# A change to a kernel

A Trainium2 kernel in raw Bass. Each change is traced through the code before it is run; then its result is given, and at the end why.

## The inputs

From the reference program:

~~~python
D_MODEL = 1024
BATCH = 1
SEQ = 1024
DEPTH = 2
DEC_BATCH = 8
DEC_SEQ = 8
PAST_LEN = 2048
PAGE_SIZE = 128
F32 = jnp.float32
N_EVEN = (DEPTH + 1) // 2
N_ODD = DEPTH // 2
GLA_HEADS = 4
GLA_DK = 64
GLA_DV = 128
GLA_GATE_RANK = 16
GLA_TAU = 16.0
GLA_CHUNK = 16
DSA_HEADS = 8
DSA_KV_HEADS = 2
DSA_GROUP = DSA_HEADS // DSA_KV_HEADS
HEAD_DIM = 64
IDX_HEADS = 8
IDX_DIM = 64
DSA_TOPK = 256
DSA_QBLOCK = 128
SWA_HEADS = 16
SWA_KV_HEADS = 4
SWA_GROUP = SWA_HEADS // SWA_KV_HEADS
WINDOW = 128
ROPE_THETA = 150000.0
D_FF = -(-8 * D_MODEL // (3 * 256)) * 256
ALPHA = (2.0 * DEPTH) ** 0.25
BETA = (8.0 * DEPTH) ** -0.25
LN_EPS = 1e-5
RMS_EPS = 1e-6
EVEN_COLS = (GLA_HEADS * GLA_DK, GLA_HEADS * GLA_DK, GLA_HEADS * GLA_DV, GLA_HEADS * GLA_DV, GLA_GATE_RANK,
             DSA_HEADS * HEAD_DIM, DSA_KV_HEADS * HEAD_DIM, DSA_KV_HEADS * HEAD_DIM,
             IDX_HEADS * IDX_DIM, IDX_DIM, IDX_HEADS)
EVEN_MIX = GLA_HEADS * GLA_DV + DSA_HEADS * HEAD_DIM
def setup_inputs(seed: int = 0) -> dict:
    key = jax.random.key(seed)
    ks = iter(jax.random.split(key, 32))
    nrm = lambda shape, scale: jax.random.normal(next(ks), shape, F32) * scale
    n_pages = PAST_LEN // PAGE_SIZE
    n_used = DEC_BATCH * n_pages
    n_pool = n_used + (n_used + 3) // 4
    perm = jax.random.permutation(next(ks), n_pool)
    page_table = perm[:n_used].reshape(DEC_BATCH, n_pages).astype(jnp.int32)
    return {
        "x_prompt": nrm((BATCH, SEQ, D_MODEL), 1.0),
        "x_sample": nrm((DEC_BATCH, DEC_SEQ, D_MODEL), 1.0),
        "cache_k": nrm((N_EVEN, n_pool, PAGE_SIZE, DSA_KV_HEADS, HEAD_DIM), 1.0),
        "cache_v": nrm((N_EVEN, n_pool, PAGE_SIZE, DSA_KV_HEADS, HEAD_DIM), 1.0),
        "cache_idx": nrm((N_EVEN, n_pool, PAGE_SIZE, IDX_DIM), 1.0),
        "state_gla": nrm((N_EVEN, DEC_BATCH, GLA_HEADS, GLA_DK, GLA_DV), 1.0),
        "state_swa_k": nrm((N_ODD, DEC_BATCH, WINDOW, SWA_KV_HEADS, HEAD_DIM), 1.0),
        "state_swa_v": nrm((N_ODD, DEC_BATCH, WINDOW, SWA_KV_HEADS, HEAD_DIM), 1.0),
        "page_table": page_table,
        "w_in_even": nrm((N_EVEN, D_MODEL, sum(EVEN_COLS)), D_MODEL ** -0.5),
        "gla_gate_w2": nrm((N_EVEN, GLA_GATE_RANK, GLA_HEADS * GLA_DK), GLA_GATE_RANK ** -0.5),
        "gla_gate_b": nrm((N_EVEN, GLA_HEADS * GLA_DK), 0.1),
        "gla_norm_g": 1.0 + nrm((N_EVEN, GLA_DV), 0.02),
        "w_out_even": nrm((N_EVEN, EVEN_MIX, D_MODEL), EVEN_MIX ** -0.5 * BETA),
        "w_in_odd": nrm((N_ODD, D_MODEL, sum(ODD_COLS)), D_MODEL ** -0.5),
        "swa_sinks": nrm((N_ODD, SWA_HEADS), 1.0),
        "w_out_odd": nrm((N_ODD, ODD_MIX, D_MODEL), ODD_MIX ** -0.5 * BETA),
        "ffn_w_gu": nrm((DEPTH, D_MODEL, 2 * D_FF), D_MODEL ** -0.5),
        "ffn_w_down": nrm((DEPTH, D_FF, D_MODEL), D_FF ** -0.5 * BETA),
        "ln_g": 1.0 + nrm((DEPTH, 2, D_MODEL), 0.02),
        "ln_b": nrm((DEPTH, 2, D_MODEL), 0.02),
    }
def setup_inputs(seed=0):
    import zlib
    import numpy as np
    out = dict(_drawn_inputs(seed))
    spreads = {}
    factors = {'gla_norm_g': 31.054,
     'swa_sinks': 8.0,
     'cache_k': 4.07,
     'cache_v': 3.288,
     'cache_idx': 3.466}
    for name, (base, spread) in spreads.items():
        noise = np.random.default_rng([zlib.crc32(name.encode()), seed]).standard_normal(out[name].shape)
        drawn = base * np.exp(spread * noise) if base else spread * noise
        out[name] = __import__('jax').numpy.asarray(drawn.astype(out[name].dtype))
    for name, factor in factors.items():
        out[name] = (out[name] * factor).astype(out[name].dtype)
    return out
~~~

## The kernel

This version passes the check below. Parts that the changes do not touch are left out, as marked.

~~~python
from contextlib import ExitStack
import math
import concourse.bass as bass
from concourse import mybir
ALU = mybir.AluOpType
ACT = mybir.ActivationFunctionType
AX_X = mybir.AxisListType.X
F32 = mybir.dt.float32
F32R = mybir.dt.float32r
BF16 = mybir.dt.bfloat16
I32 = mybir.dt.int32
U8 = mybir.dt.uint8
P = 128
D = 1024
KD = D // P
SEQ, DEC_BATCH, DEC_SEQ = 1024, 8, 8
NS = DEC_BATCH * DEC_SEQ
NT = SEQ // P
NTOK = SEQ + NS
TILES = NT + 1
ALPHA = 4.0 ** 0.25
LN_EPS, RMS_EPS = 1e-5, 1e-6
GLA_H, DK, DV, TAU = 4, 64, 128, 16.0
# ... lines 24 to 26 left out
C_GQ, C_GK, C_GV, C_GR, C_GG, C_IK, C_IW, C_DK, C_DV, C_DQ, C_IQ, C_END = (
# ... lines 28 to 47 left out
        at = [eng.value_load(pages[0:1, bass.ds(g * group + (b * PAGES + r), 1)], min_val=0, max_val=n_pool - 1) for r in range(group)]
# ... lines 49 to 71 left out
    def link(ins):
        count[0] += 1
        ins.then_inc(sem, 1)
        eng.wait_ge(sem, count[0])
# ... lines 76 to 79 left out
        ins = nc.vector.tensor_scalar(junk[g], x, cand[:, g:g + 1].bitcast(F32), None, ALU.is_ge, ALU.add, accum_out=cnt[:, g:g + 1])
    link(ins)
    link(nc.vector.tensor_scalar(flip[:, :], cnt[:, :], float(TOPK), -1.0 if b == SIGN_BIT else float(1 << b), ALU.is_lt, ALU.mult))
    link(nc.vector.scalar_tensor_tensor(out=cand[:, :], in0=flip[:, :], scalar=(1 << b) >> 1, in1=cand[:, :],
                                        op0=ALU.bitwise_xor, op1=ALU.bitwise_xor))
# ... lines 85 to 87 left out
    link(nc.vector.tensor_scalar(below, x, thr, None, ALU.is_lt, ALU.add, accum_out=num))
    link(nc.vector.tensor_tensor_scan(count, ones.to_broadcast([P, n]), equal, 0.0, ALU.mult, ALU.add))
    link(nc.vector.scalar_tensor_tensor(out=num, in0=num, scalar=float(TOPK - n), in1=count[:, n - 1:n], op0=ALU.add, op1=ALU.add))
    link(nc.vector.scalar_tensor_tensor(out=equal, in0=count, scalar=num, in1=equal, op0=ALU.is_gt, op1=ALU.mult))
def even_in(nc, st, A, C, O, x_tile, H, Hs):
    dq = halved([by_group(W_DQ)])
    PROJ = [(C_IQ, [(0, W_IQ, NP)]), (C_IQ + NP, [(0, W_IQ + NP, NP)]),
            (C_GG, [(0, W_GG, 16), (C_IK - C_GG, W_IK, 64), (C_IK + 64 - C_GG, W_IK, 72)]),
            (C_GQ, [(0, W_GQ, NP)]), (C_GK, [(0, W_GK, NP)]), (C_GV, [(0, W_GV, NP)]), (C_GV + NP, [(0, W_GV + NP, NP)]),
            (C_GR, [(0, W_GR, NP)]), (C_GR + NP, [(0, W_GR + NP, NP)]),
            (C_DQ, dq[0]), (C_DQ + NP, dq[1]), (C_DK, [(0, W_DK, NP)])]
    NCH, NB, CW, ND, NL = len(PROJ), (TILES + 1) // 2, 9, NT // 2, 8
# ... lines 100 to 108 left out
    for i in range(NT):
        for l in range(NL):
# ... lines 111 to 117 left out
    NB2, NQ = DEC_BATCH // 2, 4
# ... lines 119 to 122 left out
    with ExitStack() as ctx:
# ... lines 124 to 129 left out
        w2, ng = sb("w2", [17, 256]), sb("ng", [P, DV])
        lev, bsel = sb("lev", [P, NL, P], U8), sb("bsel", [NS, 8])
        ps = ctx.enter_context(nc.psum_tensor("ine_ps", [P, 8, 512], F32))
# ... lines 133 to 233 left out
        with ExitStack() as early, nc.Block() as block:
# ... lines 235 to 237 left out
            pages = isb("pages", [1, DEC_BATCH * PAGES], I32)
# ... lines 239 to 252 left out
            ix_in = [isem(f"pages{b}") for b in range(DEC_BATCH)]
# ... lines 254 to 269 left out
            def _(sp):
# ... lines 271 to 277 left out
                for dst, src in ((w2[0:16, :], A["gla_gate_w2"][0]), (w2[16:17, :], A["gla_gate_b"]), (ng[:, :], bcast_rows(A["gla_norm_g"], DV)),
# ... lines 279 to 326 left out
            def _(pe):
                I64 = st.ident[0:NS, 0:NS]
                for i in range(TILES):
                    r = rows(i)
                    pe.wait_ge(x_in[i % 2], 16 * (i // 2 + 1))
                    for h in range(2):
# ... lines 333 to 335 left out
                        for k in range(4):
                            kk = 4 * h + k
                            last = nc.tensor.transpose(ps[:, j % 8, k * P:k * P + r],
                                                       xbuf[0:r, i % 2, kk * P:(kk + 1) * P], st.ident[0:r, 0:r])
# ... lines 340 to 351 left out
                def page_transposes(m):
# ... lines 353 to 360 left out
                    for j in range(4):
                        last = nc.tensor.transpose(work[:, j * P:(j + 1) * P],
                                                   index_slot(p)[:, 4 * c + j, :, :].rearrange("p f d -> p (f d)"), st.ident[:, :])
# ... lines 364 to 493 left out
        gsb = lambda n, s, d=F32: ctx.enter_context(nc.sbuf_tensor(f"gla_{n}", s, d))
        gsem = lambda n: st.sem(f"gla_{n}")
        S = gsb("S", [P, 2, DV])
        SS = stage[:, :, :, :].rearrange("p a b c -> p (a b c)").rearrange("p (b r v) -> p b r v", b=DEC_BATCH, r=2)
        qT, kT = gsb("qT", [P, 2, 2, P]), gsb("kT", [P, 2, 2, P])
        ggT = gsb("ggT", [17, P])
        z, az = gsb("z", [P, 256]), gsb("az", [P, 256])
        z_hi, z_lo = gsb("z_hi", [P, 256], F32R), gsb("z_lo", [P, 256], F32R)
        sums_p, sums_s = gsb("sums", [P, NL + 1, P], F32R), gsb("sums8", [NS, 2, NS], F32R)
        EE = gsb("E", [P, 2, NL + 1, 2, P])
        KQ = gsb("KQ", [P, NL - 1, 2, P])
        flat = KQ[:, :, :, :].rearrange("p l a t -> p (l a t)")
        raw_p = flat[:, 0:(NL + 1) * P].rearrange("p (l t) -> p l t", t=P)
# ... lines 507 to 513 stand in the diff
        t_done, t_act, gg_act = gsem("qk_transposed"), gsem("qk_copied"), gsem("gg_copied")
        gg_done, gg_one, z_done, zm_done = gsem("gg_transposed"), gsem("gate_row_of_ones"), gsem("z_done"), gsem("z_clipped")
        sums_in, sums_ready, lg_done, kq_done, late_done = gsem("sum_matrices_in"), gsem("sum_matrices"), gsem("log_gates"), gsem("keys_queries_mixed"), gsem("late_scaled")
        az_done, ln_done = gsem("az_done"), gsem("ln_done")
# ... lines 518 to 530 stand in the diff
        for i in range(TILES):
            lev0.append(lev0[-1] + lv(i))
        half = lambda h: slice(64 * (h % 2), 64 * (h % 2) + 64)
        def parts(i):
            return ((0, 2), (2, 4), (4, 6), (6, 8), (8, 9)) if i < NT else ((0, 1), (1, 4), (4, 5))
        part0 = [0]
        for i in range(TILES):
# ... lines 538 to 541 left out
        def gate_levels(i, a, b):
            l0, l1 = (NL, NL + 1) if i == NT and a == 4 else (a, b)
            return EE[:, i % 2, l0:l1, :, 0:rows(i)]
        def final_decay(i, p, b):
            t = (rows(i) if i < NT else 8 * b + 8) - 1
            return EE[:, i % 2, NL, p, t:t + 1]
        with nc.Block() as block:
            @block.sync
            def _(sp):
# ... lines 551 to 572 left out
                for hf in range(2):
                    sp.dma_start(SS[64 * hf:64 * hf + 64, :, :, :],
# ... lines 575 to 582 left out
                sp.wait_ge(kv_used, NT + DEC_BATCH)
                for hf in range(2):
                    sp.dma_start(O[11][0].rearrange("b (r f) d v -> f d b r v", f=2)[hf],
                                 SS[64 * hf:64 * hf + 64, :, :, :]).then_inc(s_out, 16)
# ... lines 587 to 590 left out
            def _(pe):
# ... lines 592 to 595 left out
                def gate_inputs(i):
                    r = rows(i)
                    nc.tensor.transpose(misc[0:16, 256:256 + r], tile_of(i)[0:r, C_GG:C_GG + 16], st.ident[0:r, 0:r]).then_inc(gg_done, 1)
# ... lines 599 to 620 left out
                def qk_transposes(i):
                    r, T = rows(i), tile_of(i)
                    pe.wait_ge(az_done, i + 1)
                    pe.wait_ge(zm_done, i + 1)
                    for p in range(2):
                        nc.tensor.transpose(misc[:, p * P:p * P + r], T[0:r, C_GQ + p * P:C_GQ + (p + 1) * P], st.ident[0:r, 0:r])
                        last = nc.tensor.transpose(misc[:, (2 + p) * P:(2 + p) * P + r], T[0:r, C_GK + p * P:C_GK + (p + 1) * P],
                                                   st.ident[0:r, 0:r])
                    last.then_inc(t_done, 1)
                def level(i, l):
                    r, s, g = rows(i), i % 2, lev0[i] + l
                    if g >= 1:
                        pe.wait_ge(lev_used, g)
                    if l == 0:
                        pe.wait_ge(t_act, i + 1)
                        if i >= 1:
                            pe.wait_ge(o_act, i)
                    if l == 1:
                        pe.wait_ge(qk_done, i + 1)
                    if l == 4:
                        pe.wait_ge(late_done, i + 1)
                    for h in range(GLA_H):
                        kk = kT[half(h), s, h // 2, 0:r] if l == 0 else EE[half(h), s, l, h // 2, 0:r]
                        qq = qT[half(h), s, h // 2, 0:r] if l == 0 else EE[half(h), s, l, h // 2, 0:r]
                        last = nc.tensor.matmul(pair[0:r, h % 2, (h // 2) * P:(h // 2) * P + r], kk, qq, start=True, stop=True)
                    last.then_inc(lev_done, 1)
                def kin_transposes(i):
# ... lines 648 to 651 left out
                    for p in range(2):
                        last = nc.tensor.transpose(misc[0:r, p * P:(p + 1) * P], kin[:, p, 0:r], st.ident[:, :])
                    last.then_inc(kt_done, 1)
                def outputs(i):
                    r, T = rows(i), tile_of(i)
                    pe.wait_ge(lev_used, lev0[i + 1])
                    pe.wait_ge(late_done, i + 1)
# ... lines 659 to 673 stand in the diff
                        last = nc.tensor.matmul(bank[half(h), (h // 2) * DV:(h // 2 + 1) * DV], kin_of(h // 2)[:, half(h)],
                                                T[0:rows(i), C_GV + h * DV:C_GV + (h + 1) * DV], start=True, stop=True)
                    last.then_inc(kv_done, 1)
                gate_inputs(0)
                project(HEAD_UNITS[0])
                gates(0)
# ... lines 680 to 684 left out
                for i in range(NT):
                    for l in range(NL):
# ... lines 687 to 698 left out
                        level(i, l)
# ... lines 700 to 702 left out
                    pe.wait_ge(kt_act, i + 1)
                    pe.wait_ge(e_done, part0[i + 2])
                    state_products(i, misc, lambda p: kinT[:, p, :])
                level(NT, 0)
                kin_transposes(NT)
                level(NT, 1)
# ... lines 709 to 730 stand in the diff
                projection = splitting_and_evictions(act, CW, NCH, RING, late_evac)
                def gate_inputs(i):
                    act.wait_ge(gg_done, i + 1)
                    if i >= 1:
                        act.wait_ge(z_done, i)
                    if i == 0:
# ... lines 737 to 747 left out
                def qk_copies(i):
                    r = rows(i)
                    act.wait_ge(t_done, i + 1)
                    if i >= 2:
                        act.wait_ge(lev_used, lev0[i - 1])
                        act.wait_ge(late_done, i - 1)
                        act.wait_ge(kq_done, i - 1)
                    mv = misc.rearrange("p (a t) -> p a t", a=4)
                    nc.scalar.mul(qT[:, i % 2, :, 0:r], mv[:, 0:2, 0:r], DK ** -0.5)
# ... lines 757 to 761 left out
                            act.wait_ge(lev_used, lev0[i - 1])
                        act.wait_ge(x_done, part0[i] + n + 1)
                        nc.scalar.activation(gate_levels(i, a, b), exponents_of(i, a, b), ACT.Exp, scale=1 / TAU).then_inc(e_done, 1)
                def output_copies(i):
                    r = rows(i)
                    act.wait_ge(o_done, i + 1)
# ... lines 768 to 774 stand in the diff
                def output_squares(i):
                    r = rows(i)
                    act.wait_ge(o_act, i + 1)
                    for h in range(GLA_H):
                        ins = nc.scalar.activation(junk[0:r, :], o_sb[0:r, h % 2, h // 2, :], ACT.Square, accum_out=ssq[0:r, h:h + 1])
                        if h < GLA_H - 1:
                            link(ins)
# ... lines 782 to 798 left out
                for i in range(NT):
                    for l in range(NL):
# ... lines 801 to 818 left out
                            nc.scalar.preload_act_table(ACT.Exp)
                            if i >= 1:
                                inverse_rms(i - 1)
                        if l in PARTS_AT:
                            decays(i + 1, *PARTS_AT[l])
                output_copies(NT - 1)
                output_squares(NT - 1)
# ... lines 826 to 834 stand in the diff
                inverse_rms(NT)
            @block.gpsimd
            def _(pool):
                projection = low_parts(pool, nc.gpsimd.tensor_tensor, CW, NCH, RING)
                def gate(i):
                    r = rows(i)
                    pool.wait_ge(silu_done, i + 1)
                    g4 = tile_of(i)[0:r, C_GR:C_GR + 512].rearrange("p (h v) -> p h v", h=4)
                    nc.gpsimd.tensor_tensor(g4, g4, ng[0:r, :].unsqueeze(1).to_broadcast([r, 4, DV]), ALU.mult).then_inc(gate_done, 1)
                def mix(i):
                    r = rows(i)
                    pool.wait_ge(t_act, i + 1)
                    if i >= 1:
                        pool.wait_ge(late_done, i)
                    else:
                        pool.wait_ge(sums_ready, 2)
                    for l in range(1, lv(i)):
                        L = 2 ** (l - 1)
                        halves = lambda x: x.rearrange("p a (b f t) -> p a b f t", f=2, t=L)
                        to = halves(KQ[:, l - 1, :, 0:r])
                        nc.gpsimd.tensor_copy(to[:, :, :, 0, :], halves(kT[:, i % 2, :, 0:r])[:, :, :, 0, :])
                        ins = nc.gpsimd.tensor_copy(to[:, :, :, 1, :], halves(qT[:, i % 2, :, 0:r])[:, :, :, 1, :])
# ... lines 857 to 859 left out
                for i in range(NT):
                    for l in range(NL):
# ... lines 862 to 869 left out
                for b in range(DEC_BATCH):
                    nc.gpsimd.tensor_scalar(kinTb[0:NS, b, :, :], kinT[0:NS, :, :], bsel[0:NS, b:b + 1], None,
                                            ALU.mult).then_inc(kb_done, 1)
            @block.vector
            def _(dve):
# ... lines 875 to 889 left out
                def scaled(i):
                    r, E = rows(i), EE[:, i % 2]
                    dve.wait_ge(e_done, part0[i] + 2)
                    dve.wait_ge(kq_done, i + 1)
                    dve.wait_ge(t_act, i + 1)
                    nc.vector.tensor_tensor(kin[:, :, 0:r], E[:, 0, :, 0:r], kT[:, i % 2, :, 0:r], ALU.mult)
                    nc.vector.tensor_tensor(E[:, 1:4, :, 0:r], E[:, 1:4, :, 0:r], KQ[:, 0:3, :, 0:r], ALU.mult).then_inc(qk_done, 1)
                def late_scaled(i):
                    r, E = rows(i), EE[:, i % 2]
# ... lines 899 to 905 stand in the diff
                    if g >= 1:
                        dve.wait_ge(lev_used, g)
                    for hf in range(2):
                        ins = nc.vector.copy_predicated(
                            A_sb[0:r, hf, :, 0:r], lev[0:r, l:l + 1, 0:r].to_broadcast([r, 2, r]),
                            pair[0:r, hf, 0:2 * P].rearrange("s (h t) -> s h t", h=2)[:, :, 0:r])
                    ins.then_inc(lev_used, 1)
                def decay_state(i, state, b, bank):
                    for p in range(2):
                        ins = nc.vector.scalar_tensor_tensor(
                            out=state[:, p, :], in0=state[:, p, :], scalar=final_decay(i, p, b),
                            in1=bank[:, p * DV:(p + 1) * DV], op0=ALU.mult, op1=ALU.add)
                    ins.then_inc(kv_used, 1)
                def mean_square(i):
                    r = rows(i)
                    dve.wait_ge(sq_done, i + 1)
                    nc.vector.tensor_scalar(ssq[0:r, :], ssq[0:r, :], 1.0 / DV, RMS_EPS, ALU.mult, ALU.add).then_inc(ms_done, 1)
                def gated_output(i):
                    r, T = rows(i), tile_of(i)
                    dve.wait_ge(rs_done, i + 1)
                    dve.wait_ge(gate_done, i + 1)
                    for h in range(GLA_H):
                        gr = T[0:r, C_GR + h * DV:C_GR + (h + 1) * DV]
                        ins = nc.vector.scalar_tensor_tensor(out=gr, in0=o_sb[0:r, h % 2, h // 2, :], scalar=rs[0:r, h:h + 1],
                                                             in1=gr, op0=ALU.mult, op1=ALU.mult)
                    ins.then_inc(y_done, 1)
                link(nc.vector.memset(A_sb[:, :, :, :], 0.0))
# ... lines 933 to 940 left out
                for i in range(NT):
                    for l in range(NL):
                        if l == 3:
                            log_gates(i + 1)
                        take_level(i, l)
                        if l == 1:
                            clip(i + 1)
# ... lines 948 to 953 stand in the diff
                    dve.wait_ge(kv_done, i + 1)
                    dve.wait_ge(o_done, i + 1)
                    decay_state(i, S, 0, misc)
                link(nc.vector.memset(A_sb[0:NS, :, :, 0:NS], 0.0))
                take_level(NT, 0)
                late_scaled(NT)
                mean_square(NT - 1)
                for l in range(1, lv(NT)):
                    take_level(NT, l)
# ... lines 963 to 969 stand in the diff
                        gated_output(NT)
                dve.wait_ge(y_done, TILES)
def dsa_out(nc, st, A, C, O, YTs, hT, bias_ahead, KI, KT, IKT, heads_T, lent, causal):
    HEADS = [(kv, g) for g in range(4) for kv in range(2)]
    NH, PAIRS, NO, RING_T, RING_X = len(HEADS), len(HEADS) // 2, TILES, 4, 4
    W0, KI0 = C_GR, C_IK
    S0, RING_Q, RING_B = 2 + AHEAD, 3, 2 + AHEAD
    T_GR, T_DQ, T_END = 0, 512, 1024
# ... lines 978 to 997 left out
        plan, at, spent, given = {}, 0, 0.0, 0.0
# ... lines 999 to 1030 left out
    with ExitStack() as ctx:
# ... lines 1032 to 1044 left out
        IQ = sb("IQ", [P, RING_Q, 512])
        identb = sb("identb", [P, P], BF16)
        Pb, PT = sb("P", [P, 2, SEQ]), sb("PT", [P, 2, NT, P])
# ... lines 1048 to 1051 left out
        ps = ctx.enter_context(nc.psum_tensor("dsa_ps", [P, 8, 512], F32))
# ... lines 1053 to 1061 left out
        o_done, y_done = sem("o_done"), sem("y_done")
# ... lines 1063 to 1065 left out
        half = lambda kv: slice(64 * kv, 64 * kv + 64)
# ... lines 1067 to 1076 left out
        with nc.Block() as block:
# ... lines 1078 to 1115 left out
            def _(pe):
# ... lines 1117 to 1120 left out
                def query_transposes(name):
                    kind, s = name
                    if kind == "iq":
                        T = IQ[:, s % RING_Q, :]
                        pe.wait_ge(iq_in[s % RING_Q], 16)
                    else:
                        T = tile(s)[:, T_DQ:T_DQ + 512]
                        wait_tile(pe, s)
                    slot_free(name)
                    for g in range(4):
                        last = nc.tensor.transpose(bank(name)[:, g * P:(g + 1) * P], T[:, g * P:(g + 1) * P], st.ident[:, :])
# ... lines 1132 to 1147 left out
                def dots(u):
                    _, t, h, c = u
                    n = min(512, (t + 1) * P - 512 * c)
                    nc.tensor.matmul(ps[:, dot_bank[u], 0:n], iqT[half(h % 2), h // 2, :],
                                     IKT[half(h % 2), 512 * c:512 * c + n], start=True, stop=True).then_inc(dot_done, 1)
                def scores(n):
# ... lines 1154 to 1167 left out
                    for c, (c0, w) in enumerate(cut):
                        for kv in range(2):
                            last = nc.tensor.matmul(ps[:, 2 * kv + c, 0:w], qTs[i % 2][half(kv), m, :],
                                                    KT[half(kv), c0:c0 + w], start=False, stop=True)
                            if c == len(cut) - 1:
                                last.then_inc(s_done, 1)
                def transpose_probs(i, n):
                    a = i * NH + n
                    pe.wait_ge(e_done, a + 1)
                    for c in range(ptg(i)):
                        slot_free(("p", i, n, c))
                        for j in range(4 * c, min(4 * c + 4, BLOCK[i] + 1)):
                            last = nc.tensor.transpose(bank(("p", i, n, c))[:, (j % 4) * P:(j % 4 + 1) * P],
                                                       Pb[:, a % 2, j * P:(j + 1) * P], st.ident[:, :])
                        last.then_inc(t_done, 1)
                def values(i, n):
# ... lines 1184 to 1192 left out
                    last.then_inc(o_done, 1)
                def x_transposes(j):
                    r = rows(out_tile[j])
                    pe.wait_ge(norm_done, j + 1)
                    for hf in range(2):
                        slot_free(("x", j, hf))
                        for k in range(4):
                            kk = 4 * hf + k
                            last = nc.tensor.transpose(bank(("x", j, hf))[:, k * P:k * P + r],
                                                       X[0:r, j % RING_X, kk * P:(kk + 1) * P], st.ident[0:r, 0:r])
                        last.then_inc(t_done, 1)
                def y_transposes(i):
                    T = tile(i)
                    pe.wait_ge(y_done, i + 1)
                    for hf in range(2):
                        slot_free(("y", i, hf))
                        for k in range(4):
                            c0 = (T_GR, T_DQ)[hf] + k * P
                            last = nc.tensor.transpose(bank(("y", i, hf))[:, k * P:(k + 1) * P], T[:, c0:c0 + P], st.ident[:, :])
# ... lines 1212 to 1250 left out
            def _(act):
# ... lines 1252 to 1279 left out
                def copy_probs(i, n):
                    a = i * NH + n
                    if a >= 2:
                        act.wait_ge(o_done, a - 1)
# ... lines 1284 to 1378 left out
            def _(dve):
                link = chained(dve, dch)
                link(nc.vector.tensor_scalar(identb[:, :], st.ident[:, :], NEG, None, ALU.mult))
# ... lines 1382 to 1431 left out
                def scaled_outputs(i):
                    T = tile(i)
                    dve.wait_ge(e_done, (i + 1) * NH)
                    link(nc.vector.reciprocal(rs[:, :], sm[:, i % 2, :]))
                    dve.wait_ge(o_done, (i + 1) * NH)
                    for kv in range(2):
                        ins = nc.vector.tensor_tensor(
                            T[:, T_DQ + kv * 256:T_DQ + (kv + 1) * 256].rearrange("p (g d) -> p g d", g=4),
# ... lines 1440 to 1471 left out
def dsa_sample(nc, st, A, C, O, Hs, XT, bias_ahead, KI, prompt_KT, IKT, heads_T, lent, causal):
# ... lines 1473 to 1478 left out
    NB, NP_ = DEC_BATCH, DEC_BATCH // 2
    scr_y = nc.dram_tensor("scratch_y", (NS, 512), F32, kind="Internal").ap()
    n_pool = A["cache_k"].shape[1]
    with ExitStack() as ctx:
# ... lines 1483 to 1496 left out
        Pb, PT = sb("P", [P, LK]), sb("PT", [P, PAGES + 1, P])
# ... lines 1498 to 1503 left out
        ps = ctx.enter_context(nc.psum_tensor("smp_ps", [P, 8, 512], F32))
# ... lines 1505 to 1516 left out
        o_done, y_done, y_out, y_in, yt_done, yt_copied = (sem("o"), sem("y"), sem("y_out"), sem("y_in"),
# ... lines 1518 to 1535 left out
        with nc.Block() as block:
# ... lines 1537 to 1573 left out
            def _(pe):
                I64 = st.ident[0:NS, 0:NS]
# ... lines 1576 to 1581 left out
                for f in range(2):
                    for t in range(4):
                        last = nc.tensor.transpose(ps[:, 3 + f, t * P:(t + 1) * P], KI[:, 4 * f + t, 0:P], st.ident[:, :])
                    last.then_inc(ix_done, 1)
                for a in range(AHEAD):
                    for g in range(4):
                        last = nc.tensor.transpose(ps[:, 5 + a, g * P:(g + 1) * P], IQ[:, a, g * P:(g + 1) * P], st.ident[:, :])
# ... lines 1589 to 1609 left out
                def keys_T(p):
                    for b in (2 * p, 2 * p + 1):
                        pe.wait_ge(k_in[b % 4], 16 * PAGES * (b // 4 + 1))
                        for q in range(4):
# ... lines 1614 to 1616 left out
                            for j in range(4):
                                last = nc.tensor.transpose(ps[:, 5 + g % 2, j * P:(j + 1) * P], Kp[b % 4][:, 4 * q + j, :],
                                                           st.ident[:, :])
# ... lines 1620 to 1624 left out
                for p in range(NP_):
# ... lines 1626 to 1645 left out
                    for c in range(5):
# ... lines 1647 to 1649 left out
                        for j in range(4 * c, min(4 * c + 4, PAGES + 1)):
                            n = P if j < PAGES else DEC_SEQ
                            last = nc.tensor.transpose(ps[0:n, 5 + g % 2, (j % 4) * P:(j % 4 + 1) * P],
                                                       Pb[:, j * P:j * P + n], st.ident[:, :])
                        last.then_inc(pt_done, 1)
                    if p == NP_ - 1:
                        pe.wait_ge(more_in, 32)
                        for a in range(2):
                            for g in range(4):
                                last = nc.tensor.transpose(ps[:, 2 + a, g * P:(g + 1) * P], IQ[:, a, g * P:(g + 1) * P], st.ident[:, :])
# ... lines 1660 to 1671 left out
                    last.then_inc(o_done, 1)
# ... lines 1673 to 1691 left out
                for f in range(2):
                    pe.wait_ge(pt_copied, 5 * NP_)
                    for t in range(4):
                        last = nc.tensor.transpose(ps[:, 5 + f, t * P:(t + 1) * P], KI[:, 4 * f + t, W_KI:W_KI + P], st.ident[:, :])
# ... lines 1696 to 1702 left out
            def _(act):
# ... lines 1704 to 1717 left out
                for d, (a, h, c) in enumerate(dots):
# ... lines 1719 to 1725 left out
                    if d == ONE - 1:
                        act.wait_ge(weights, 1)
                        for hh in range(8):
                            nc.scalar.activation(diag[:, hh, :], st.ident[:, :], ACT.Copy, scale=iws[:, 1, hh:hh + 1]).then_inc(diag_made, 1)
# ... lines 1730 to 1740 left out
                for p in range(NP_):
# ... lines 1742 to 1751 left out
                    if p >= 1:
                        act.wait_ge(o_done, p)
# ... lines 1754 to 1765 left out
                for h in range(8):
                    nc.scalar.activation(first_diag[:, h, :], st.ident[:, :], ACT.Copy, scale=iws[:, AHEAD, h:h + 1]).then_inc(fd_made, 1)
# ... lines 1768 to 1785 left out
            def _(dve):
# ... lines 1787 to 1832 left out
                for p in range(NP_):
# ... lines 1834 to 1843 left out
                    dve.wait_ge(o_done, p + 1)
# ... lines 1845 to 1852 left out
    def __init__(self, st, ctx, tag, l, which, X, A, order=tuple(range(TILES))):
# ... lines 1854 to 1900 left out
def ffn_up(nc, st, w, tag, q, side):
    S_B11, S_B21, S_T1, S_T2, S_T3, S_T4, S_B22 = range(7)
    X_A11, X_A12, X_S1, X_S2, X_S3, X_A22, X_S4 = range(7)
    CR, CW = 3, 256
# ... lines 1905 to 1908 left out
    with ExitStack() as ctx:
# ... lines 1910 to 1922 left out
        pair = sb("pair", [P, CR, CW])
        ps = ctx.enter_context(nc.psum_tensor(f"{tag}_ps", [P, 6, 512], F32))
# ... lines 1925 to 1953 left out
        def t_sums(j):
            b = j % 2
            b11, b21, b12, b22 = raw[:, b, 0, 0:KH, :], raw[:, b, 0, KH:KD, :], raw[:, b, 1, 0:KH, :], raw[:, b, 1, KH:KD, :]
            T = lambda s: w_t[:, b, s, :, :]
            return [(T(S_T1), b12, b11), (T(S_T2), b22, T(S_T1)), (T(S_T3), b22, b12), (T(S_T4), b21, T(S_T2))]
# ... lines 1959 to 1971 left out
        with nc.Block() as block:
            @block.sync
            def _(sp):
                def store_sums(i, which):
                    for q in which if 0 <= i < PAIRS else ():
                        (c, h), m = PAIR_ORDER[q], PER_PAIR * i + q
                        sp.wait_ge(pair_made, m + 1)
                        sp.dma_start(st.pair_dram[c, i, :, CW * h:CW * h + CW], pair[:, m % CR, :]).then_inc(pair_out[m % CR], 16)
# ... lines 1980 to 2107 left out
            def _(pool):
                def pair_sums(i, which):
                    for q in which if 0 <= i < PAIRS else ():
# ... lines 2111 to 2121 left out
                        nc.gpsimd.tensor_tensor(pair[:, m % CR, :], x, y, sign).then_inc(pair_made, 1)
# ... lines 2123 to 2223 left out
def ffn_down(nc, st, A, l, tag, XT, y_out, a_out, pairs_out):
# ... lines 2225 to 2261 left out
    def place_add(key, tile, half):
        nonlocal count
        add_before[key] = touched.get((tile, half), 0)
        count += 1
        add_at[key] = touched[(tile, half)] = count
# ... lines 2267 to 2275 left out
    with ExitStack() as ctx:
# ... lines 2277 to 2285 left out
        ps = ctx.enter_context(nc.psum_tensor(f"{tag}_ps", [P, 8, 512], F32))
# ... lines 2287 to 2293 left out
        w_sum_done, late_done = sem("w_sum_done"), sem("a_sum_done")
# ... lines 2295 to 2302 left out
        with nc.Block() as block:
# ... lines 2304 to 2378 left out
            def _(pe):
# ... lines 2380 to 2400 left out
                def transposes(i):
                    pe.wait_ge(ln.norm_done, ln.pos[i] + 1)
                    for h in range(2):
# ... lines 2404 to 2408 left out
                        for k in range(4):
                            kk = 4 * h + k
                            last = nc.tensor.transpose(ps[:, j % 2, k * P:k * P + r], X[0:r, i, kk * P:(kk + 1) * P],
                                                       st.ident[0:r, 0:r])
# ... lines 2413 to 2444 left out
            def _(act):
                def split(n):
# ... lines 2447 to 2453 left out
                    if n in late_at:
                        act.wait_ge(late_done, late_at[n] + 1)
# ... lines 2456 to 2527 left out
            def _(pool):
                for n in range(STEPS):
# ... lines 2530 to 2534 left out
                    if n in late_at:
# ... lines 2536 to 2538 left out
                        nc.gpsimd.tensor_tensor(a_raw[:, n % RA, :], a_last[:, hx, kx, :], a_last[:, hy, ky, :],
                                                sign).then_inc(late_done, 1)
# ... lines 2541 to 2547 left out
            def _(dve):
# ... lines 2549 to 2590 left out
                nc.vector.tensor_tensor(fold[:, :], st.ident[:, 0:NS], st.ident[:, NS:P], ALU.add).then_inc(fold_made, 1)
# ... lines 2592 to 2640 left out
def odd_in_projection(nc, st, A, C, w, XT, H, window):
    tag = "ino"
    chunks = halved(ODD_CHUNKS)
    NCH, NB = len(chunks), (TILES + 1) // 2
# ... lines 2645 to 2655 left out
        ps = ctx.enter_context(nc.psum_tensor(f"{tag}_ps", [P, 8, 512], F32))
# ... lines 2657 to 2781 left out
def swa_out(nc, st, A, C, O, H, YTs, hT):
    NU, NO = 4, TILES
    out_tile = [NT] + list(range(NT))
    half = lambda v: slice(64 * v, 64 * v + 64)
# ... lines 2786 to 2806 left out
    with ExitStack() as ctx:
# ... lines 2808 to 2812 left out
        KT, qT = sb("KT", [P, 2, SEQ]), sb("qT", [P, 2, 8, P])
# ... lines 2814 to 2816 left out
        Pb, PT, YT = sb("P", [P, 2, 4, 2 * P]), sb("PT", [P, 2, 8, P]), sb("YT", [P, 2, KD, P])
        ps = ctx.enter_context(nc.psum_tensor("odd_ps", [P, 8, 512], F32))
# ... lines 2819 to 2824 left out
        o_done, y_done, mm_done, added = sem("o"), sem("y"), sem("mm_done"), sem("added")
# ... lines 2826 to 2837 left out
        with nc.Block() as block:
# ... lines 2839 to 2865 left out
            def _(pe):
# ... lines 2867 to 2870 left out
                def q_and_k(i):
                    T = H[:, i, :]
                    if i >= 2:
                        pe.wait_ge(s_done, NU * (i - 1))
                    for hf in range(2):
                        slot_free(("q", i, hf))
                        for j in range(4):
                            last = nc.tensor.transpose(bank(("q", i, hf))[:, j * P:(j + 1) * P],
                                                       T[:, SQ + (4 * hf + j) * P:SQ + (4 * hf + j + 1) * P], st.ident[:, :])
                        last.then_inc(t_done, 1)
                    slot_free(("k", i))
                    for m in range(2):
                        last = nc.tensor.transpose(bank(("k", i))[:, m * P:(m + 1) * P],
                                                   T[:, SK + m * P:SK + (m + 1) * P], st.ident[:, :])
                    last.then_inc(t_done, 1)
                def scores(i, u):
# ... lines 2887 to 2899 left out
                    for g2 in range(2):
                        for v in range(2):
                            last = nc.tensor.matmul(o2[v][:, g2 * w:(g2 + 1) * w], qT[half(v), i % 2, 4 * m + 2 * b + g2, :],
# ... lines 2903 to 2915 left out
                def values(i, u):
# ... lines 2917 to 2929 left out
                    last.then_inc(o_done, 1)
# ... lines 2931 to 2994 left out
            def read_probs(eng, op, i, u, v):
                U, n = NU * i + u, 2 * blocks(i)
                if U >= 2:
                    eng.wait_ge(o_done, U - 1)
# ... lines 2999 to 3076 left out
            def _(dve):
# ... lines 3078 to 3104 left out
                def normalise(i, m):
# ... lines 3106 to 3110 left out
                    dve.wait_ge(o_done, NU * i + 2 * m + 2)
# ... lines 3112 to 3166 left out
def swa_sample(nc, st, A, O, H, XT, window):
    NB, NK = DEC_BATCH, P + DEC_SEQ
    Kb, Vb, band_f, sink = window
    T = H[:, NT, :]
    with ExitStack() as ctx:
# ... lines 3172 to 3178 left out
        Pb, PT = sb("P", [P, NB, NK]), sb("PT", [P, NB, P])
        PTn = sb("PTn", [DEC_SEQ, NB, P])
        ps = ctx.enter_context(nc.psum_tensor("sws_ps", [P, 8, 512], F32))
        vn_in, ready, dch = sem("v_new_in"), sem("ready"), sem("dve_step")
        q_done, q_copied, k_done, k_copied = sem("qT"), sem("qT_copied"), sem("kT"), sem("kT_copied")
        s_done, m_done, e_done, pt_done, pt_copied = sem("scores"), sem("max"), sem("probs"), sem("pT"), sem("pT_copied")
        p_scaled, o_done, y_act, y_dve, stored = sem("p_scaled"), sem("o"), sem("y_act"), sem("y_dve"), sem("stored")
        def score(b, n=NK):
            return ps[:, b // 3, (b % 3) * NK:(b % 3) * NK + n]
        with nc.Block() as block:
            @block.sync
            def _(sp):
                for b in range(NB):
                    sp.dma_start(Vn[:, b, :], T[8 * b:8 * b + 8, SV:SV + 256]).then_inc(vn_in, 16)
                for o, src, c in ((O[12], A["state_swa_k"], SK), (O[13], A["state_swa_v"], SV)):
                    sp.dma_start(o[0, :, 0:P - DEC_SEQ].rearrange("b w k d -> b (w k d)"),
                                 src[0, :, DEC_SEQ:P].rearrange("b w k d -> b (w k d)")).then_inc(stored, 16)
                    for b in range(NB):
                        sp.dma_start(o[0, b, P - DEC_SEQ:P].rearrange("w k d -> w (k d)"), T[8 * b:8 * b + 8, c:c + 256]).then_inc(stored, 16)
                sp.wait_ge(stored, 32 + 32 * NB)
            @block.tensor
            def _(pe):
# ... lines 3201 to 3232 left out
                for b in range(NB):
# ... lines 3234 to 3238 left out
                    if b % 4 == 3:
                        last.then_inc(o_done, 1)
# ... lines 3241 to 3248 left out
            def _(act):
# ... lines 3250 to 3276 left out
                act.wait_ge(o_done, 1)
# ... lines 3278 to 3280 left out
            def _(dve):
# ... lines 3282 to 3300 left out
                dve.wait_ge(o_done, 2)
# ... lines 3302 to 3311 left out
def rest(nc, st, A, C, O, hT, hs):
    def y_rows(t0, t1):
        both = ((0, SEQ, O[0][0]), (SEQ, NTOK, O[1].rearrange("b s d -> (b s) d")))
# ... lines 3315 to 3318 left out
    with ExitStack() as mix:
        H = mix.enter_context(nc.sbuf_tensor("H1", [P, TILES, SCOLS], F32))
# ... lines 3321 to 3334 left out
class State:
# ... lines 3336 to 3351 left out
    def sbuf(self, name, shape, dt=F32):
        return self.ctx.enter_context(self.nc.sbuf_tensor(name, shape, dt))
def build(nc, A, C, O):
    with ExitStack() as ctx:
        st = State(nc, ctx)
        st.ident = st.sbuf("ident", [P, P])
        s_c = st.sem("const_in")
        with nc.Block() as block:
            @block.sync
            def _(sp):
                sp.dma_start(st.ident[:, :], C["ident"]).then_inc(s_c, 16)
# ... lines 3363 to 3368 left out
        with ExitStack() as mix:
            Hs = mix.enter_context(nc.sbuf_tensor("Hs", [P, C_END], F32))
            with ExitStack() as mixp:
                H = mixp.enter_context(nc.sbuf_tensor("H", [P, NT, C_DK], F32))
# ... lines 3373 to 3377 left out
            KT, IKT = (ys.enter_context(nc.sbuf_tensor(f"prompt_{n}", [P, SEQ], F32, side="right")) for n in ("KT", "IKT"))
# ... lines 3379 to 3404 left out
    sums = [s > t]
    for n in range(7):
        L = 2 ** n
        same, first = s // (2 * L) == t // (2 * L), t // L % 2 == 0
# ... lines 3409 to 3411 left out
    one = (s // 8 == t // 8)[0:64, 0:64]
# ... lines 3413 to 3418 left out
    for pair in range(4):
# ... lines 3420 to 3423 left out
    for pair in range(4):
# ... lines 3425 to 3458 left out
~~~

## The check

Each version is built for the chip and then run in the instruction-level simulator with its race detector on. The run must end, and the outputs must be finite and agree with the reference within bounds. A version can fail by a data race, a semaphore race, a deadlock, NaN or inf, wrong values, a read of memory that it has not written, or a refusal by the build. The simulator fills memory that was never written with NaN and refuses most reads of bytes that still belong to an earlier tile.

## Change 1, to the kernel above

~~~diff
--- before.py
+++ after.py
@@ -507,7 +507,9 @@
         raw_s = flat[0:NS, (NL + 1) * P:(NL + 2) * P].rearrange("p (l t) -> p l t", t=NS)
         A_sb = gsb("A", [P, 2, 2, P])
         qin, kin, kinT = gsb("qin", [P, 2, 2, P]), gsb("kin", [P, 2, P]), gsb("kinT", [P, 2, P])
-        oT, o_sb = KQ[:, 4, :, :].rearrange("p a (h t) -> p a h t", h=2), gsb("o", [P, 2, 2, DV])
+        qin_at = KQ[:, 3:NL - 1, :, :].rearrange("p l a t -> p (l a t)").rearrange("p (a x) -> p a x", a=2)
+        qin_of = qin_at.rearrange("p a (b t) -> p a b t", b=DEC_BATCH)
+        o_sb = gsb("o", [P, 2, 2, DV])
         ssq, rs = gsb("ssq", [P, 4]), gsb("rs", [P, 4])
         junk = gsb("junk", [P, DV])
         pair, misc = ps[:, 5:7, :], ps[:, 7, :]
@@ -518,13 +520,17 @@
         x_done, e_done, qk_done = gsem("exponents_done"), gsem("exp_done"), gsem("scaled_done")
         lev_done, lev_used = gsem("level_done"), gsem("level_used")
         kt_done, kt_act = gsem("kin_transposed"), gsem("kin_copied")
-        o_done, o_act, ot_done, ot_act = gsem("o_done"), gsem("o_copied"), gsem("oT_done"), gsem("oT_copied")
+        o_done, o_act, batch_done = gsem("o_done"), gsem("o_copied"), gsem("batch_outputs_done")
         kv_done, kv_used = gsem("kv_done"), gsem("kv_used")
         sq_done, ms_done, rs_done, y_done = gsem("sq_done"), gsem("ms_done"), gsem("rs_done"), gsem("y_done")
         silu_done, gate_done = gsem("silu_done"), gsem("gate_done")
         dch, ach, kb_done = gsem("dve_step"), gsem("act_step"), gsem("kin_masked")
         ss_in, s_out, h_saved = gsem("sample_state_in"), gsem("state_out"), gsem("h_saved")
         kinTb = EE[:, (NT + 1) % 2]
+        def heads_out(i, hf):
+            return pair[:, hf, 0:2 * DV].rearrange("p (a v) -> p a v", a=2) if i < NT else ps[:, hf:4:2, 0:DV]
+        def batch_bank(b):
+            return ps[:, 4 + b % 4, :]
         def lv(i):
             return NL if i < NT else 4
         lev0 = [0]
@@ -659,15 +665,20 @@
                     if i >= 1:
                         pe.wait_ge(kv_used, i)
                     for h in range(GLA_H):
-                        o = pair[0:r, h % 2, (h // 2) * DV:(h // 2 + 1) * DV]
-                        nc.tensor.matmul(o, A_sb[0:r, h % 2, h // 2, 0:r], T[0:r, C_GV + h * DV:C_GV + (h + 1) * DV],
-                                         start=True, stop=False)
+                        o = heads_out(i, h % 2)[0:r, h // 2, :]
+                        last = nc.tensor.matmul(o, A_sb[0:r, h % 2, h // 2, 0:r], T[0:r, C_GV + h * DV:C_GV + (h + 1) * DV],
+                                                start=(i < NT), stop=(i == NT))
                         if i < NT:
                             last = nc.tensor.matmul(o, qin[half(h), i % 2, h // 2, 0:r], S[half(h), h // 2, :],
                                                     start=False, stop=True)
-                        else:
-                            last = nc.tensor.matmul(o, oT[:, h % 2, h // 2, :], st.ident[:, :], start=False, stop=True)
                     last.then_inc(o_done, 1)
+                def batch_outputs(r):
+                    for b in range(DEC_BATCH):
+                        for hf in range(2):
+                            last = nc.tensor.matmul(heads_out(NT, hf)[0:NS, r, :], qin_of[half(hf), r, b, :], SS[half(hf), b, r, :],
+                                                    start=(b == 0), stop=False)
+                            if b == DEC_BATCH - 1:
+                                last.then_inc(batch_done, 1)
                 def state_products(i, bank, kin_of):
                     T = tile_of(i)
                     for h in range(GLA_H):
@@ -709,22 +720,17 @@
                 pe.wait_ge(late_done, NT + 1)
                 pe.wait_ge(late_evac, NB * (NCH - CW))
                 pe.wait_ge(ss_in, 32)
-                for h in range(GLA_H):
-                    for b in range(DEC_BATCH):
-                        last = nc.tensor.matmul(ps[:, 4 * (h % 2), (h // 2) * NS + 8 * b:(h // 2) * NS + 8 * b + 8],
-                                                SS[half(h), b, h // 2, :], qin[half(h), NT % 2, h // 2, 8 * b:8 * b + 8],
-                                                start=True, stop=True)
-                    if h < GLA_H - 2:
-                        level(NT, 2 + h)
-                last.then_inc(ot_done, 1)
-                pe.wait_ge(ot_act, 2)
+                for r in range(2):
+                    batch_outputs(r)
+                    level(NT, 2 + r)
+                pe.wait_ge(batch_done, GLA_H)
                 outputs(NT)
                 pe.wait_ge(kt_act, NT + 1)
                 for b in range(DEC_BATCH):
                     pe.wait_ge(kb_done, b + 1)
                     if b >= 4:
                         pe.wait_ge(kv_used, NT + b - 3)
-                    state_products(NT, ps[:, b % 4, :], lambda p: kinTb[0:NS, b, p, :])
+                    state_products(NT, batch_bank(b), lambda p: kinTb[0:NS, b, p, :])
             @block.scalar
             def _(act):
                 link = chained(act, ach)
@@ -768,7 +774,7 @@
                     if i >= 1:
                         act.wait_ge(y_done, i)
                     for hf in range(2):
-                        ins = nc.scalar.copy(o_sb[0:r, hf, :, :], pair[0:r, hf, 0:2 * DV].rearrange("p (a v) -> p a v", a=2))
+                        ins = nc.scalar.copy(o_sb[0:r, hf, :, :], heads_out(i, hf)[0:r, :, :])
                         if hf == 0:
                             link(ins)
                     ins.then_inc(o_act, 1)
@@ -826,9 +832,6 @@
                 kin_copy(NT)
                 log_mean_square(NT - 1)
                 inverse_rms(NT - 1)
-                act.wait_ge(ot_done, 1)
-                for hf in range(2):
-                    nc.scalar.copy(oT[:, hf, :, :], ps[:, 4 * hf, 0:2 * NS].rearrange("p (h t) -> p h t", h=2)).then_inc(ot_act, 1)
                 output_copies(NT)
                 output_squares(NT)
                 log_mean_square(NT)
@@ -899,7 +902,13 @@
                     dve.wait_ge(e_done, part0[i + 1])
                     if i < NT:
                         nc.vector.tensor_tensor(E[:, 4:NL, :, 0:r], E[:, 4:NL, :, 0:r], KQ[:, 3:NL - 1, :, 0:r], ALU.mult)
-                    nc.vector.tensor_tensor(qin[:, i % 2, :, 0:r], E[:, NL, :, 0:r], qT[:, i % 2, :, 0:r], ALU.mult).then_inc(late_done, 1)
+                        nc.vector.tensor_tensor(qin[:, i % 2, :, 0:r], E[:, NL, :, 0:r], qT[:, i % 2, :, 0:r], ALU.mult).then_inc(late_done, 1)
+                        return
+                    by_batch = lambda x: x.rearrange("p a (b t) -> p a b t", b=DEC_BATCH)
+                    own = qin_at[:, :, 0:(DEC_BATCH - 1) * (NS + 8)].rearrange("p a (b x) -> p a b x", x=NS + 8)[:, :, :, 0:8]
+                    e, q, n = by_batch(E[:, NL, :, 0:r]), by_batch(qT[:, i % 2, :, 0:r]), DEC_BATCH - 1
+                    nc.vector.tensor_tensor(own, e[:, :, 0:n, :], q[:, :, 0:n, :], ALU.mult)
+                    nc.vector.tensor_tensor(qin_of[:, :, n, 8 * n:8 * n + 8], e[:, :, n, :], q[:, :, n, :], ALU.mult).then_inc(late_done, 1)
                 def take_level(i, l):
                     r, g = rows(i), lev0[i] + l
                     dve.wait_ge(lev_done, g + 1)
@@ -948,6 +957,9 @@
                             if i >= 1:
                                 mean_square(i - 1)
                             late_scaled(i)
+                        elif l == 2 and i == NT - 1:
+                            dve.wait_ge(late_done, NT)
+                            link(nc.vector.memset(qin_at[:, :, :], 0.0))
                         elif l == 5 and i >= 1:
                             gated_output(i - 1)
                     scaled(i + 1)
@@ -963,7 +975,7 @@
                 gated_output(NT - 1)
                 for b in range(DEC_BATCH):
                     dve.wait_ge(kv_done, NT + 1 + b)
-                    decay_state(NT, SS[:, b], b, ps[:, b % 4, :])
+                    decay_state(NT, SS[:, b], b, batch_bank(b))
                     if b == 2:
                         mean_square(NT)
                     elif b == 6:
~~~

### Trace

1. Hunks in order.
- Buffers: `oT` (a view of `KQ[:, 4]`) goes. `qin_at` and `qin_of` are new views of `KQ[:, 3:7]`. `o_sb` is unchanged.
- Semaphores and helpers: `ot_done` and `ot_act` go, `batch_done` comes. `heads_out(i, hf)` gives the `pair` banks for i < 8 and banks hf, hf+2 for i = 8. `batch_bank(b)` is bank 4 + b % 4.
- PE `outputs`: destination `heads_out`, with start and stop by i. New `batch_outputs(r)`.
- PE tail: the `oT` matmuls become `batch_outputs`, levels 2 and 3, and a wait on `batch_done`. State products move to banks 4..7.
- ACT: `output_copies` reads `heads_out`, and the `oT` copies go.
- DVE: `late_scaled(8)` writes `qin_at`. A memset of `qin_at` comes at i = 7, l = 2. `decay_state` reads `batch_bank(b)`.

2. Geometry of the views. `KQ` is [128, 7, 2, 128], so `KQ[:, 3:7]` holds 4*2*128 = 1024 contiguous elements per partition. Split with a=2 that gives 512 each, and with b=8 it gives `qin_of` [128, 2, 8, 64]. Batch b should fill its own tokens 8b..8b+7 in its 64-column block, at offset 64b + 8b = 72b. `own` takes 0:504 as 7 blocks of 72 and keeps the first 8 of each: offsets 0, 72, ..., 432. Those match b = 0..6. For b = 7, `qin_of[:, :, n, 8 * n:8 * n + 8]` is 448+56 = 504..511, inside 512. Shapes are [128,2,7,8] on all three operands, then [128,2,8]. Three free dims fit the three 3-D patterns that the Trainium skill's page on DVE scalar operands gives for `s3s3d3_tt`. All operands are fp32 in SBUF starting at partition 0, so the quadrant rule is met.

3. Are the zeros in place, and do they destroy live data? By the printed indentation `late_scaled(i)` sits under `if l == 1`, so for i = 7 it precedes the new branch at l = 2. Its first instruction reads `KQ[:, 3:7]`; its last increments `late_done` to 8. The memset waits `late_done` >= 8, so those reads are finished. The pool's writes by `mix(7)` were already awaited by `dve.wait_ge(kq_done, i + 1)` in `scaled(7)`. `mix(8)` has `range(1, 4)` and writes only `KQ[:, 0:3]`, disjoint from 3:7. `scaled(8)` reads `KQ[:, 0:3]`. The raw views at elements 0..1279 belong to the sum matrices, which `mix(0)` guards with `sums_ready`. The `link` makes DVE wait for the memset before `late_scaled(8)` writes into it. No conflict is left.

4. Does anything wait for its own later work? The memset waits on an increment DVE itself issued one level before, in `late_scaled(7)`. It is already queued ahead, so the wait ends.

5. `batch_outputs`. r=0 writes banks 0 and 1, r=1 writes banks 2 and 3. First trip: lhsT `qin_of[half(0), 0, 0, :]` is [64, 64], rhs `SS[half(0), 0, 0, :]` is [64, 128], out is [64, 128] in bank 0. The start flag is on b=0 only. Middle trip b=3 adds only on rows 24..31, the rest being zero times finite state. Last trip b=7 adds on rows 56..63. The sum is q·S for each token's own batch, the quantity the old transposed route computed. K=64 on both, M=64, N=128: legal, one bank each.

6. Does accumulation survive until `outputs(NT)`? Each head has its own bank (hf + 2r), so the `first_mm` of one head clears nothing of another, as the Trainium skill's PSUM page describes the zero region. The interposed `level(NT, 2)` and `level(NT, 3)` write banks 5 and 6. The last matmul has start=False, stop=True and targets the same rows and columns, whose bits are set. It adds. For i < 8 the flags resolve to start=True, stop=False and then the `qin` matmul, as before.

7. Row tiles. For hf=1 the batch matmuls use SBUF partitions 64..127 and write banks 1 and 3; the `A_sb[0:64]` matmul uses row tile 0 into the same banks. Two row tiles in one bank at once collide by the PSUM page. `pe.wait_ge(batch_done, GLA_H)` sits between: increments are one per (r, hf), 2*2 = 4, each on the b=7 matmul, and matmuls complete in order. At 4 all batch matmuls are done. Inside `batch_outputs`, different row tiles always go to different banks.

8. Are banks 0..3 free early? The former code wrote banks 0 and 4 here and touched 1..3 only later. The waits before are `late_done` NT+1, which follows `e_done` part0[9] (every exponent read by ACT), and `late_evac` NB*(NCH-CW), the projection evictions. The bank assignment of projection and exponents is in left-out lines. By their names those two waits cover both kinds of reader, and the upstream z and gate readers all precede the last exponentials. No printed line shows a later reader of banks 1..3.

9. State products in banks 4..7. b=0 goes to bank 4, formerly the second `oT` bank, covered by the waits of step 8. b=1 and b=2 go to banks 5 and 6: last readers are `take_level(NT, 3)`, covered by `pe.wait_ge(lev_used, lev0[i + 1])` in `outputs(NT)`. The copy of tile 7's outputs is covered by `o_act` before `level(NT, 0)`. b=3 goes to bank 7: `kin_copy(NT)` is covered by `kt_act` NT+1, and `decay_state(7)` by `kv_used` 8. b=4 reuses bank 4 after `kv_used` >= 9, the decay of b=0; b=7 reuses bank 7 after 12. Sources are all at partitions 0..63, one row tile; bank 6's earlier row-64 writes ended before DVE read them.

10. Engine overlap. ACT's `output_copies(8)` reads banks 0, 2 then 1, 3 after `o_done` 9, while PE and DVE work in banks 4..7. Disjoint. The view `ps[:, hf:4:2, 0:DV]` gives 2 banks for hf = 0 and 1, and `[0:r, :, :]` is [64, 2, 128] like `o_sb[0:64, hf]`. The errata page allows reading several banks in one instruction. Every element read was written.

11. Removed waits. `act.wait_ge(ot_done, 1)` and `pe.wait_ge(ot_act, 2)` guarded `oT` and the banks 0 and 4 that it was copied from. `o_sb` reuse is still held by `y_done`, and PSUM by `o_done`. SS: DVE's first write `decay_state(NT, SS[:, 0], ...)` waits `kv_done` 9, issued on PE after all batch matmuls, so its reads are over.

12. Circular waits at the tail. DVE runs `take_level(NT, 0)`, then `late_scaled(NT)`, and PE issued levels 0 and 1 before waiting `late_done` 9. PE then issues level 2, which needs `lev_used` of level 1, given by DVE once `mean_square(NT - 1)` passes; that needs only ACT's squares of tile 7, queued before the removed block. `gated_output(NT - 1)` follows without needing `batch_done`. No cycle.

13. Weighing. No fault was found. The riskiest access is the accumulation into banks 1 and 3 from another row tile, closed by `pe.wait_ge(batch_done, GLA_H)`. The next is the zeroing of the `KQ` tail, closed by `dve.wait_ge(late_done, NT)` and the `link`. The remaining doubt is the left-out owners of banks 1..3. The forecast is that the version passes.

Verdict before the run: it passes the check (chance of passing: 88 in 100).

### Result

The version passed the check.

## Why change 1 passed

A near version failed with a data race:

~~~text
PsumBankConflict: PSUM bank conflict (core 0): PE WRITE(ine_ps) and the earlier PE WRITE(ine_ps) both use PSUM bank 3, partitions 0-31, and nothing orders them: the earlier instruction is PE instruction #3421 and engine PE is only synchronized with PE instructions through #3405. PSUM collision: two Tensor Engine matmuls from different row tiles (stationary operands at SBUF partitions 64 and 0, tiling mode 64x64) write the same PSUM bank quadrant (partitions 0-63 and 0-63) without ordering. The PE array runs different row tiles of one tiling mode concurrently; on trn2 this is NRT error 1004 (PSUM_COLLISION) at 4 or more fp32 columns per matmul and silently wrong sums at 1-2 columns.
[cut]
~~~

From that version to this one:

~~~diff
--- before.py
+++ after.py
@@ -521,5 +521,5 @@
         lev_done, lev_used = gsem("level_done"), gsem("level_used")
         kt_done, kt_act = gsem("kin_transposed"), gsem("kin_copied")
-        o_done, o_act = gsem("o_done"), gsem("o_copied")
+        o_done, o_act, batch_done = gsem("o_done"), gsem("o_copied"), gsem("batch_outputs_done")
         kv_done, kv_used = gsem("kv_done"), gsem("kv_used")
         sq_done, ms_done, rs_done, y_done = gsem("sq_done"), gsem("ms_done"), gsem("rs_done"), gsem("y_done")
@@ -673,8 +673,11 @@
                                                     start=False, stop=True)
                     last.then_inc(o_done, 1)
-                def batch_outputs(h):
-                    o = heads_out(NT, h % 2)[0:NS, h // 2, :]
+                def batch_outputs(r):
                     for b in range(DEC_BATCH):
-                        nc.tensor.matmul(o, qin_of[half(h), h // 2, b, :], SS[half(h), b, h // 2, :], start=(b == 0), stop=False)
+                        for hf in range(2):
+                            last = nc.tensor.matmul(heads_out(NT, hf)[0:NS, r, :], qin_of[half(hf), r, b, :], SS[half(hf), b, r, :],
+                                                    start=(b == 0), stop=False)
+                            if b == DEC_BATCH - 1:
+                                last.then_inc(batch_done, 1)
                 def state_products(i, bank, kin_of):
                     T = tile_of(i)
@@ -718,8 +721,8 @@
                 pe.wait_ge(late_evac, NB * (NCH - CW))
                 pe.wait_ge(ss_in, 32)
-                for h in range(GLA_H):
-                    batch_outputs(h)
-                    if h < GLA_H - 2:
-                        level(NT, 2 + h)
+                for r in range(2):
+                    batch_outputs(r)
+                    level(NT, 2 + r)
+                pe.wait_ge(batch_done, GLA_H)
                 outputs(NT)
                 pe.wait_ge(kt_act, NT + 1)
~~~

The easiest place to break was the handover of a PSUM bank between two row tiles. For odd heads, `batch_outputs` reads its stationary operand `qin_of[half(hf), ...]` at partitions 64 to 127 and writes banks 1 and 3. `outputs(NT)` then writes the same rows of those banks from `A_sb[0:r, ...]`, a stationary operand at partition 0.

The near version ran heads 2 and 3 after `level(NT, 3)`. The only relevant wait, `pe.wait_ge(lev_used, lev0[i + 1])`, reached back no further than that level. The message fits: bank 3, stationary operands at 64 and 0, PE synchronized through #3405, earlier matmul #3421. The gap of 16 equals the two heads' 2 × 8 matmuls, so #3421 is likely head 3's last one.

This version issues `batch_outputs(1)` before `level(NT, 3)` and adds `pe.wait_ge(batch_done, GLA_H)`, met by four increments, one per bank, each on a `b == DEC_BATCH - 1` matmul. The later level wait alone would likely cover bank 3 too (not run).

The deciding rule is stated by the message and by the Trainium skill's PSUM page: different row tiles of one tiling mode may not write one bank quadrant without ordering.

The trace in hindsight. The forecast was right. Step 7 decided it: it found the two row tiles meeting in banks 1 and 3 and counted `batch_done` to 4. The trace did not mention that the wait on `lev_used` in `outputs(NT)` now also reaches past the batch matmuls, because `level(NT, 3)` comes after them. Step 8 rested on left-out lines for the former users of banks 1 to 3. The pass settles that doubt for the simulator, as it does steps 3 and 12 on the zeroed `KQ` tail and the tail's waits. It settles nothing about the chip.

To carry over. When a change makes one accumulation group span matmuls whose operands start in different row tiles of one tiling mode, check for a completion wait or an explicit drain between the tiles, and count which PE instruction the last existing wait really reaches.
